# A change to a kernel

A Trainium2 kernel in Tile. Each change is traced through the code before it is run; then its result is given, and at the end why.

## The inputs

From the reference program:

~~~python
D_MODEL = 1024
BATCH = 1
SEQ = 256
DEPTH = 2
GRID_W = 64
CTX_LEN = 256
N_MIXERS = 2
N_HEADS = 16
N_KV_HEADS = 4
HEAD_DIM = D_MODEL // N_HEADS
GROUP = N_HEADS // N_KV_HEADS
Q_DIM = N_HEADS * HEAD_DIM
KV_DIM = N_KV_HEADS * HEAD_DIM
WINDOW = 128
BLOCK = 128
ROPE_THETA = 10000.0
ROPE_QUARTER = HEAD_DIM // 4
CONV_WIDTH = 3
D_FF = 2816
N_MOD = 9
RMS_EPS = 1e-6
NEG_INF = -1e30
HALF_STEP = 0.5
kernel_name = 'hybrid_shortconv_swa_macaron_dit'
_drawn_inputs = setup_inputs
def setup_inputs(seed: int = 0) -> dict:
    key = jax.random.key(seed)
    ks = jax.random.split(key, 16)
    n_conv = (DEPTH + 1) // N_MIXERS
    n_attn = DEPTH // N_MIXERS
    def w(k, shape, fan_in, gain=1.0):
        return gain * fan_in ** -0.5 * jax.random.normal(k, shape, jnp.float32)
    return {
        'x': jax.random.normal(ks[0], (BATCH, SEQ, D_MODEL), jnp.float32),
        'c': jax.random.normal(ks[1], (BATCH, D_MODEL), jnp.float32),
        'ctx': jax.random.normal(ks[2], (BATCH, CTX_LEN, D_MODEL), jnp.float32),
        'c_ctx': jax.random.normal(ks[3], (D_MODEL,), jnp.float32),
        'w_mod': w(ks[4], (DEPTH, D_MODEL, N_MOD * D_MODEL), D_MODEL, 0.5),
        'b_mod': 0.02 * jax.random.normal(ks[5], (DEPTH, N_MOD * D_MODEL), jnp.float32),
        'norm_g': 1.0 + 0.05 * jax.random.normal(ks[6], (DEPTH, 6, D_MODEL), jnp.float32),
        'ffn_w_gu': w(ks[7], (DEPTH, 2, D_MODEL, 2 * D_FF), D_MODEL),
        'ffn_w_down': w(ks[8], (DEPTH, 2, D_FF, D_MODEL), D_FF),
        'conv_w_in': w(ks[9], (n_conv, D_MODEL, 3 * D_MODEL), D_MODEL),
        'conv_w': w(ks[10], (n_conv, CONV_WIDTH, D_MODEL), CONV_WIDTH),
        'conv_w_out': w(ks[11], (n_conv, D_MODEL, D_MODEL), D_MODEL),
        'attn_w_qkv': w(ks[12], (n_attn, D_MODEL, Q_DIM + 2 * KV_DIM), D_MODEL),
        'attn_w_o': w(ks[13], (n_attn, Q_DIM, D_MODEL), Q_DIM),
        'attn_sink': 0.5 * jax.random.normal(ks[14], (n_attn, N_HEADS), jnp.float32),
    }
def setup_inputs(seed=0):
    import zlib
    import numpy as np
    out = dict(_drawn_inputs(seed))
    spreads = {}
    factors = {'attn_sink': 8.0}
    for name, (base, spread) in spreads.items():
        noise = np.random.default_rng([zlib.crc32(name.encode()), seed]).standard_normal(out[name].shape)
        drawn = base * np.exp(spread * noise) if base else spread * noise
        out[name] = __import__('jax').numpy.asarray(drawn.astype(out[name].dtype))
    for name, factor in factors.items():
        out[name] = (out[name] * factor).astype(out[name].dtype)
    return out
~~~

## The kernel

This version passes the check below. Parts that the changes do not touch are left out, as marked.

~~~python
from contextlib import ExitStack
import numpy as np
import concourse.bass as bass
import concourse.bacc as bacc
import concourse.tile as tile
from concourse import mybir
from concourse.bass_utils import run_bass_kernel_spmd
from concourse.masks import make_identity
F32 = mybir.dt.float32
F32R = mybir.dt.float32r
BF16 = mybir.dt.bfloat16
AF = mybir.ActivationFunctionType
ALU = mybir.AluOpType
AX = mybir.AxisListType
P = 128
D = 1024
KT = D // P
S = 256
N = 2 * S
DFF = 2816
FT = DFF // P
CHUNKS = {0: ((0, 7), (7, 14), (14, 22)), 2: ((0, 7), (7, 14), (14, 22)), 3: ((0, 6), (6, 14), (14, 22))}
SEVEN = {3: 4}
POOLED = (3, 4, 5)
HQ, HKV, HD = 16, 4, 64
GRID_W = 64
EPS = 1e-6
SLOT = 8
RING = 8
DOTS = [0, 3, 4, 5]
PAIRS = [1, 2, 6, 7]
ORDER = "ddwxzwdwdwswdwwsddwdss"
START = "c0 d000 d010 c1 d001 r0 d011 s0 r1 p0 s1 r2 p1 n04 d301 n06 n10 r3 n02 n00 n14 r4 d310 h0 t0 d400 r5 . d401 h1 d311 n12 d300 d411 h2 d410 . h3 r6 d500 r7 d510 h4 . t1 d501 d511 . n16 h5 h6 . h7 . . ."
RAW = 6
TAIL = [[[(0, 1), (2, 3), (4, 5), (6, 7)], [(0,), (1,), (2,), (3,), (4,), (5,), (6,), (7,)]], [[(0, 1), (2,), (3,), (4,), (5,), (6,), (7,)], [(0,), (1,), (2,), (3,), (4,), (5,), (6,), (7,)]], [[(0, 1), (2, 3), (4,), (5,), (6,), (7,)], [(0, 1), (2, 3), (4,), (5,), (6,), (7,)]], [[(0, 1), (2, 3), (4,), (5,), (6,), (7,)], [(0,), (1,), (2,), (3,), (4,), (5,), (6,), (7,)]]]
HEADS = [[[], []], [[(0, 1), (2,), (3,)], [(0,), (1,), (2,), (3,)]], [[(0, 1), (2,), (3,)], [(0,), (1,), (2,), (3,)]], [[], []]]
CONV_HEAD = 2
AT_TAIL = [(2.34, 3.97, 15.14, 16.36), (2.26, 3.97, 15.49, 17.43), (2.59, 3.6, 14.42, 17.25), (2.03, 2.96, 12.85, 16.35)]
AT_HEAD = [(2.1, 4.38, 12.64, 12.75), (3.64, 4.86, 13.86, 15.27), (3.45, 5.01, 14.82, 16.43), (1.54, 2.67, 12.39, 14.05)]
NMODS = (7, 6, 15)
PACE = 1
QUERIES = [(0, 1), (2, 3), (4,), (5,)]
LATE = 16
TURN = 3
SPARE = (0, 1, 0, 1, 0)
ATT = "s0 q6 s0 q7 x0 p s1 p s1 t00 x1 s2 r0 t01 t02 r1 s2 t03 v00 s3 v01 t10 t11 v02 s3 t12 v03 t13 v10 v11 t20 v12 s4 t21 v20 s4 v13 t22 t23 s5 t30 v21 s5 t31 v22 v30 v23 t32 t33 s6 t40 v31 s6 t41 v40 v32 o000 o001 t42 v41 v33 t43 o002 s7 t50 t51 o003 v50 v42 v43 s7 t52 t60 o010 v51 t53 t61 v52 v60 o011 t62 v53 t70 v61 t71 v62 t72 v70 t63 o012 v71 v63 t73 o013 v72 v73 o100 o101 o102 o103"
EXPT = 1
SCALE = "VAAG"
POOL = {0, 256, 2, 3, 1, 259, 260, 263, 264, 147, 148, 155, 156, 163, 165, 169, 170, 173, 176, 177, 178, 179, 54, 56, 58, 60, 61, 64, 68, 71, 72, 78, 91, 92, 94, 95, 223, 97, 99, 230, 103, 104, 233, 106, 235, 108, 236, 240, 114, 243, 245, 246, 247, 248, 249, 255}
X = slice(0, S)
Z = slice(S, N)
ALL = slice(0, N)
MODS = [(0, 1, 1), (0, 0, 1), (0, 2, 1), (0, 4, 1), (0, 3, 1), (0, 5, 1), (0, 7, 1), (0, 6, 1), (0, 8, 1),
        (1, 1, 1), (1, 0, 1), (1, 2, 1), (1, 4, 1), (1, 3, 1), (1, 5, 0), (1, 7, 0), (1, 6, 0), (1, 8, 0)]
def q_perm():
    heads = []
    for t in range(8):
        p, j = divmod(t, 4)
        heads += [8 * p + j, 8 * p + 4 + j]
    return np.concatenate([np.arange(h * HD, (h + 1) * HD) for h in heads])
def tiles_of(w):
    k, m = w.shape
    return w.reshape(k // P, P, m // P, P).transpose(2, 0, 1, 3)
def slots_of(seq):
    n = seq.shape[0]
    return seq.reshape(n // SLOT, SLOT, P, P).transpose(0, 2, 1, 3).reshape(n // SLOT, P, SLOT * P)
def halves_of(w):
    k = w.shape[0] // P
    return w.reshape(k // 2, 2, P, 2, 512).transpose(3, 0, 2, 1, 4).reshape(k, P, D)
def ffn_slots(w_gu, w_down, chunks, seven=FT):
    gu = tiles_of(w_gu)
    dn = tiles_of(w_down)
    out = []
    for a, b in chunks:
        c = min(max(a, seven), b)
        if a < c:
            out.append(slots_of(np.stack([gu[a:c], gu[FT + a:FT + c]], 1).reshape(-1, P, P)))
        for m in range(c, b, 2):
            for f, k in ((FT, 0), (0, 0), (0, 4), (FT, 4)):
                out.append(slots_of(gu[f + m:f + m + 2, k:k + 4].reshape(-1, P, P)))
        out.append(slots_of(dn[:, a:b].reshape(-1, P, P)))
    return out
def lay_out(i):
    f = np.float32
    w = []
    w += ffn_slots(i["ffn_w_gu"][0, 0], i["ffn_w_down"][0, 0], CHUNKS[0])
    w[0][:4] = slots_of(w[0][:4].reshape(4, P, KT, P).transpose(2, 0, 1, 3).reshape(-1, P, P))
    ci = tiles_of(i["conv_w_in"][0]).reshape(3, 8, KT, P, P)
    w.append(slots_of(ci[[1, 2, 0]].transpose(1, 0, 2, 3, 4).reshape(-1, P, P)))
    w.append(slots_of(tiles_of(i["conv_w_out"][0]).reshape(-1, P, P)))
    w += ffn_slots(i["ffn_w_gu"][0, 1], i["ffn_w_down"][0, 1], CHUNKS[2])
    w += ffn_slots(i["ffn_w_gu"][1, 0], i["ffn_w_down"][1, 0], CHUNKS[3], SEVEN[3])
    qkv = i["attn_w_qkv"][0]
    pm = q_perm()
    q = slots_of(tiles_of(qkv[:, pm]).reshape(-1, P, P))
    v = qkv[:, D + 256:].reshape(2, 4, P, 256).transpose(0, 2, 1, 3).reshape(2, P, 1024)
    w += [q[:6], slots_of(tiles_of(qkv[:, D:D + 256]).reshape(-1, P, P)), v, q[6:]]
    w.append(halves_of(i["attn_w_o"][0][pm]))
    gu = tiles_of(i["ffn_w_gu"][1, 1]).reshape(2, FT, KT, P, P)
    w.append(slots_of(gu.transpose(1, 0, 2, 3, 4).reshape(-1, P, P)))
    w.append(halves_of(i["ffn_w_down"][1, 1]))
    wst = np.concatenate(w, 0)
    wm = i["w_mod"].reshape(2, D, 9, D).transpose(0, 2, 3, 1)
    wm = np.stack([wm[l, c] for l, c, _ in MODS]).reshape(len(MODS), KT, P, D)
    front = wm[:2].copy()
    wm[0] = front[:, DOTS].transpose(1, 0, 2, 3).reshape(KT, P, D)
    wide = front[:, PAIRS].reshape(2, 2, 2, P, KT, P).transpose(1, 4, 5, 0, 2, 3).reshape(2, 4, 2, P, 512)
    wm[1] = wide.transpose(0, 1, 3, 2, 4).reshape(KT, P, D)
    bm = i["b_mod"].reshape(2, 9, KT, P)
    bm = np.stack([bm[l, c] for l, c, _ in MODS]).transpose(2, 0, 1)
    ng = i["norm_g"].reshape(12, KT, P).transpose(2, 0, 1)
    cw = i["conv_w"][0].reshape(3, KT, P).transpose(2, 0, 1)
    xz = np.concatenate([i["x"][0], i["ctx"][0]], 0).reshape(N, KT, P).transpose(2, 1, 0)
    d = np.arange(HD)
    axis, half, quar = d // 32, (d // 16) % 2, d % 16
    tok = np.arange(S)
    inv = f(10000.0) ** (-(np.arange(16, dtype=f)) / f(16))
    pos = np.stack([(tok // GRID_W).astype(f), (tok % GRID_W).astype(f)])
    ang = pos[axis] * inv[quar][:, None]
    cos = np.tile(np.cos(ang), (2, 1)).astype(f)
    sin = np.tile(np.sin(ang), (2, 1)).astype(f)
    rot = np.zeros((P, P), f)
    for o in range(P):
        if half[o % HD] == 0:
            rot[o + 16, o] = -1.0
        else:
            rot[o - 16, o] = 1.0
    a = np.arange(P)
    m0 = np.where(a[None, :] <= a[:, None], 0.0, -1e30).astype(f)
    m1 = np.where(a[:, None] <= a[None, :], 0.0, -1e30).astype(f)
    cst = np.concatenate([cos, sin, cos * f(HD ** -0.5), sin * f(HD ** -0.5), rot, m0, m1], 1)
    cc = np.stack([i["c"].reshape(D), i["c_ctx"].reshape(D)])
    cp = cc.reshape(2, KT, P).transpose(2, 1, 0)
    vec = np.concatenate([cp.reshape(P, -1), bm.reshape(P, -1), ng.reshape(P, -1), cw.reshape(P, -1)], 1)
    arrays = dict(xz=xz, wst=wst, wmd=wm.reshape(-1, P, D), vec=vec, cst=cst, cc=cc.reshape(1, 2 * D),
                  snk=i["attn_sink"].reshape(1, HQ))
    return {k: np.ascontiguousarray(a) for k, a in arrays.items()}
CUTS = [(0, slice(0, 512)), (1, slice(0, 512)), (1, slice(0, S)), (1, slice(S, 512))]
class Kernel:
    def __init__(self, ctx, tc, a):
        self.tc, self.nc, self.a = tc, tc.nc, a
        nc = self.nc
        ent = ctx.enter_context
        self.cp = ent(tc.tile_pool(name="cp", bufs=1))
        self.ring = ent(tc.tile_pool(name="ring", bufs=RING))
        self.wk = ent(tc.tile_pool(name="wk", bufs=2))
        self.ps = ent(tc.tile_pool(name="ps", bufs=4, space=bass.MemoryType.PSUM))
        self.st = ent(tc.tile_pool(name="st", bufs=2, space=bass.MemoryType.PSUM))
        self.ut = ent(tc.tile_pool(name="ut", bufs=2, space=bass.MemoryType.PSUM))
        self.slot_at = 0
        self.slots = {}
        self.mod_at = 0
        self.mods = {}
        self.mod_due = None
        self.all_raw = 1 << 30
        self.late = ()
        cp = self.cp
        crow = []
        for v in range(2):
            t = self.ring.tile([1, D], F32, name="crow", tag="raw", bufs=RAW)
            nc.sync.dma_start(out=t, in_=a["cc"][:, v * D:(v + 1) * D])
            crow.append(t)
        nvec = a["vec"].shape[1]
        self.vec = cp.tile([P, nvec], F32, name="vec")
        nc.sync.dma_start(out=self.vec, in_=a["vec"])
        n0 = 2 * KT
        nb = n0 + len(MODS) * KT
        self.bm = lambda m: self.vec[:, n0 + m * KT:n0 + (m + 1) * KT]
        self.g = lambda l, j: self.vec[:, nb + (6 * l + j) * KT:nb + (6 * l + j + 1) * KT]
        self.cw = lambda j, m: self.vec[:, nb + 96 + j * KT + m:nb + 96 + j * KT + m + 1]
        self.xra = cp.tile([P, KT, N], F32, name="xr")
        self.xr = [self.xra[:, k] for k in range(KT)]
        self.one = cp.tile([P, 1], F32, name="one")
        nc.gpsimd.memset(self.one, 1.0)
        self.mean = cp.tile([P, 1], F32, name="mean")
        nc.gpsimd.memset(self.mean, 1.0 / D)
        self.mhalf = cp.tile([P, 2], F32, name="mhalf")
        nc.gpsimd.memset(self.mhalf, -0.5)
        self.ident = cp.tile([P, P], F32, name="ident")
        make_identity(nc, self.ident)
        self.sp = cp.tile([P, KT, 2], F32, name="sp")
        nc.scalar.activation(self.sp.rearrange("p k v -> p (k v)"), self.vec[:, 0:n0], AF.Silu)
        self.sc = [cp.tile([P, D], F32, name=f"sc{v}", tag=f"sc{v}") for v in range(2)]
        self.crow = crow
    def silu_rows(self, v):
        nc = self.nc
        for q in range(2):
            b = self.bank()
            nc.tensor.matmul(b, self.one[0:1, :].to_broadcast([1, P]), self.crow[v][:, q * 512:(q + 1) * 512], start=True, stop=True)
            nc.scalar.activation(self.sc[v][:, q * 512:(q + 1) * 512], b, AF.Silu)
    def load(self):
        nc, s = self.nc, self.slot_at
        spare = s >= self.all_raw and SPARE[s % 5] and not self.no_wmd[0] <= s < self.no_wmd[1]
        self.slot_at += 1
        raw = self.ring.tile([P, SLOT * P], F32, name="raw", **(dict(tag="wmd", bufs=2) if spare else dict(tag="raw", bufs=RAW)))
        sub = nc.gpsimd if s in POOL else nc.vector
        dma = nc.sync.dma_start(out=raw, in_=self.a["wst"][s])
        if s < 12:
            self.keep(dma)
        hi = self.ring.tile([P, SLOT * P], F32R, name="whi", tag="whi")
        lo = self.ring.tile([P, SLOT * P], F32R, name="wlo", tag="wlo")
        nc.scalar.activation(hi, raw, AF.Copy)
        d = sub.tensor_tensor(lo, raw, hi.bitcast(F32), ALU.subtract)
        if s in self.late:
            self.keep(d)
        return hi, lo
    def raw(self, s):
        assert s == self.slot_at, (s, self.slot_at)
        self.slot_at += 1
        raw = self.ring.tile([P, SLOT * P], F32, name="raw", tag="raw", bufs=RAW)
        self.nc.sync.dma_start(out=raw, in_=self.a["wst"][s])
        return raw
    def split(self, src, sub=None):
        hi = self.ring.tile([P, SLOT * P], F32R, name="whi", tag="whi")
        lo = self.ring.tile([P, SLOT * P], F32R, name="wlo", tag="wlo")
        self.nc.scalar.activation(hi, src, AF.Copy)
        (sub or self.nc.vector).tensor_tensor(lo, src, hi.bitcast(F32), ALU.subtract)
        return hi, lo
    def wslot(self, s):
        if s not in self.slots:
            assert s == self.slot_at, (s, self.slot_at)
            self.slots = {q: v for q, v in self.slots.items() if q > s - 12}
            self.slots[s] = self.load()
        return self.slots[s]
    def wtile(self, base, i):
        if base == 0 and i < 4 * KT:
            i = i % KT * 4 + i // KT
        s, j = divmod(i, SLOT)
        hi, lo = self.wslot(base + s)
        return hi[:, j * P:(j + 1) * P], lo[:, j * P:(j + 1) * P]
    def mod_fetch(self):
        m, j = divmod(self.mod_at, KT)
        self.mod_at += 1
        wt = self.ring.tile([P, D], F32, name="wmd", tag="wmd", bufs=2)
        self.nc.sync.dma_start(out=wt, in_=self.a["wmd"][m * KT + j])
        self.mod_due = (m, j, wt)
    def mod_step(self, last=False):
        nc = self.nc
        due = self.mod_due
        self.mod_due = None
        if not last:
            self.mod_fetch()
        if due is None:
            return
        m, j, wt = due
        l, c, both = MODS[m]
        if j == 0:
            self.mods[l, c] = [self.cp.tile([P, KT], F32, name=f"mod{l}_{c}_{v}") for v in range(1 + both)]
# ... lines 249 to 258 left out
    def dot(self, wt, v, b, out):
        junk = self.wk.tile([P, D], BF16, name="junk", tag="junk", bufs=1)
        self.keep(self.nc.vector.tensor_tensor_reduce(junk, wt, self.sc[v], 1.0, b, ALU.mult, ALU.add, out))
    def keep(self, inst):
        self.tc.stamp_issue_order_token(inst.ins, "kept")
    def mods_until(self, n):
        while self.mod_at < n * KT:
            self.mod_step()
        if self.mod_due is not None:
            self.mod_step(True)
    def rms_of(self, parts, keep=lambda i: i):
        nc = self.nc
        prb = self.st.tile([P, 512], F32, name="prb", tag="st")
# ... lines 272 to 276 left out
        ms = self.wk.tile([P, 2], F32, name="ms", tag="ms")
        keep(nc.vector.tensor_scalar(ms, pst, EPS, None, ALU.add))
        r = self.wk.tile([P, 2], F32, name="rr", tag="rr")
        nc.gpsimd.tensor_tensor(r, ms, self.mhalf, ALU.pow)
        return prb, r
    def spread(self, prb, r):
        for t in range(2):
            self.nc.tensor.transpose(prb[:, t * P:(t + 1) * P], r[:, t:t + 1].to_broadcast([P, P]), self.ident)
        return prb[:, :S]
    def half_bank(self):
        return self.ut.tile([P, 512], F32, name="ut", tag="ut")[:, :S]
    def new_h(self):
        self.h = [(self.cp.tile([P, N], F32R, name=f"hh{k}", tag=f"hh{k}"),
                   self.cp.tile([P, N], F32R, name=f"hl{k}", tag=f"hl{k}")) for k in range(KT)]
    def norms(self, v, y, parts, nxt):
# ... lines 292 to 297 left out
        for k in range(0, KT, 2):
            u = self.ut.tile([P, 512], F32, name="ut", tag="ut").rearrange("p (a s) -> p a s", a=2)
# ... lines 300 to 302 left out
            if k == 0:
                acc = sq = self.wk.tile([P, 2, S], F32, name="acc", tag="junk", bufs=1)
            else:
                sq = self.wk.tile([P, 2, S], F32, name="sq", tag="sq")
# ... lines 307 to 324 left out
    @staticmethod
    def weave(works, chain=None, at=()):
        at, t = list(at), 0.0
        for w in works:
            for us in w:
                t += us
                while at and t >= at[0]:
                    at.pop(0)
                    next(chain, None)
        for _ in chain or ():
            pass
    def groups(self, jobs, sl, rhs, base):
        nc = self.nc
        n = sl.stop - sl.start
        last = len(rhs) - 1
        for i, (rhi, rlo) in enumerate(rhs):
            for pt, w in jobs:
                whi, wlo = self.wtile(base, w + i)
                nc.tensor.matmul(pt[:, :n], whi, rhi[:, sl], start=i == 0, stop=False)
                nc.tensor.matmul(pt[:, :n], wlo, rhi[:, sl], start=False, stop=False)
                nc.tensor.matmul(pt[:, :n], whi, rlo[:, sl], start=False, stop=i == last)
            yield 3 * len(jobs) * n / 2350
    def bank(self):
        return self.ps.tile([P, 512], F32, name="mm", tag="mm")
    def hilo(self, pair, sl, src, sub=None, keep=False):
        hi, lo = pair
        self.nc.scalar.activation(hi[:, sl], src, AF.Copy)
        i = (sub or self.nc.vector).tensor_tensor(lo[:, sl], src, hi[:, sl].bitcast(F32), ALU.subtract)
        if keep:
            self.keep(i)
    def new_act(self, n):
        return [(self.cp.tile([P, N], F32R, name=f"ah{k}", tag=f"ah{k}"),
                 self.cp.tile([P, N], F32R, name=f"al{k}", tag=f"al{k}")) for k in range(n)]
    def new_y(self):
        return self.cp.tile([P, KT, N], F32, name="y", tag="y")
    def gate_up(self, sl, base, ms, act):
        nc = self.nc
        n = sl.stop - sl.start
        banks = [self.bank() for _ in range(2 * len(ms))]
        tiles = [(2 * m + q) * KT for m in ms for q in range(2)]
        if len(ms) == 1 and sl is ALL:
            for b, w in zip(banks, tiles):
                yield from self.groups([(b, w)], sl, self.h, base)
        else:
            for w in tiles:
                self.wtile(base, w)
            yield from self.groups(list(zip(banks, tiles)), sl, self.h, base)
        for i, m in enumerate(ms):
            pg, pu = banks[2 * i:2 * i + 2]
            sg = self.wk.tile([P, N], F32, name="sg", tag="tmp", bufs=4)
            nc.scalar.activation(sg[:, :n], pg[:, :n], AF.Silu)
            pr = self.wk.tile([P, N], F32, name="pr", tag="tmp", bufs=4)
            self.keep(nc.vector.tensor_mul(pr[:, :n], pu[:, :n], sg[:, :n]))
            self.hilo(act[m], sl, pr[:, :n], keep=True)
    def forms(self):
        nc, ring = self.nc, self.ring
        hf = self.cp.tile([P, KT, N], F32, name="hf", tag="y")
        for k in (4, 0, 5, 1, 6, 2, 7, 3):
            hi, lo = (t.bitcast(F32) for t in self.h[k])
            (nc.gpsimd if k % 4 in (1, 3) else nc.vector).tensor_tensor(hf[:, k], hi, lo, ALU.add)
        fx, fz, bx, bz = (hf[:, k:k + 4, h] for k in (0, 4) for h in (X, Z))
        tiles = [[ring.tile([P, 4, S], F32R, name="tf", tag=t) for t in ("whi", "wlo")] for _ in range(3)]
        front = [[t[:, Z] for t in self.h[k]] for k in range(4)]
        nc.vector.tensor_tensor(fx, fx, fz, ALU.subtract)
        nc.vector.tensor_tensor(fz, bz, fz, ALU.subtract)
        nc.scalar.activation(tiles[0][0], fz, AF.Copy)
        nc.vector.tensor_tensor(tiles[0][1], fz, tiles[0][0].bitcast(F32), ALU.subtract)
        nc.vector.scalar_tensor_tensor(bz, fx, -1.0, bz, ALU.mult, ALU.subtract)
        nc.scalar.activation(tiles[1][0], bz, AF.Copy)
        nc.vector.tensor_tensor(tiles[1][1], bz, tiles[1][0].bitcast(F32), ALU.subtract)
        for k, (hi, lo) in enumerate(front):
            nc.scalar.activation(hi, fx[:, k], AF.Copy)
            nc.vector.tensor_tensor(lo, fx[:, k], hi.bitcast(F32), ALU.subtract)
        nc.vector.scalar_tensor_tensor(bx, bz, -1.0, bx, ALU.mult, ALU.subtract)
        nc.scalar.activation(tiles[2][0], bx, AF.Copy)
        nc.vector.tensor_tensor(tiles[2][1], bx, tiles[2][0].bitcast(F32), ALU.subtract)
        t3, t2, t4 = ([(hi[:, k], lo[:, k]) for k in range(4)] for hi, lo in tiles)
        b11, b21, b22 = ([(hi[:, h], lo[:, h]) for hi, lo in self.h[k:k + 4]] for k, h in ((0, X), (4, X), (4, Z)))
        return b11, t3, t2, b21, [tuple(f) for f in front], t4, b22
    def pair(self, s, forms, act):
        nc = self.nc
        b11, t3, t2, b21, t1, t4, b22 = forms
        gp = lambda i: nc.gpsimd if i in POOLED else None
        def product(bank, w, rhs, first=False):
            hi, lo = w
            for m in range(2):
                out = bank[:, m * S:(m + 1) * S]
                for k in range(4):
                    c = slice((4 * m + k) * P, (4 * m + k + 1) * P)
                    rh, rl = rhs[k]
                    mm = lambda w, r, start=False, stop=False: nc.tensor.matmul(out, w, r, start=start, stop=stop, skip_group_check=True)
                    mm(hi[:, c], rh, start=first and m == 0 and k == 0)
                    mm(lo[:, c], rh)
                    mm(hi[:, c], rl, stop=k == 3)
        tmp = lambda name, tag, **kw: self.wk.tile([P, N], F32, name=name, tag=tag, **kw)
        a11 = self.raw(s)
        w = self.split(a11, gp(0))
        ba = self.bank()
        product(ba, w, b11, True)
        yield
        up = tmp("up", "tmp", bufs=4)
        nc.scalar.activation(up, ba, AF.Copy)
        a21 = self.raw(s + 1)
        s3 = self.ring.tile([P, SLOT * P], F32, name="raw", tag="raw", bufs=RAW)
        nc.vector.tensor_add(s3, a11, a21)
        w = self.split(s3, gp(1))
        a22 = self.raw(s + 2)
        nc.vector.tensor_add(a21, a21, a22)
        bb = self.bank()
        product(bb, w, t3, True)
        gz = tmp("gz", "tmp", bufs=4)
        nc.scalar.activation(gz, bb, AF.Copy)
        nc.vector.tensor_add(a11, a21, a11)
        w = self.split(a11, gp(2))
        product(ba, w, t2)
        gx = tmp("gx", "sq")
        nc.scalar.activation(gx, ba, AF.Copy)
        a12 = self.raw(s + 3)
        w = self.split(a12, gp(3))
        bc = self.bank()
        product(bc, w, b21, True)
        nc.vector.tensor_add(up, up, bc)
        w = self.split(a21, gp(4))
        product(ba, w, t1)
        nc.vector.tensor_add(gz, gz, ba)
        nc.scalar.activation(gz, gz, AF.Silu, scale=-1.0)
        w = self.split(a22, gp(5))
        product(bb, w, t4)
        nc.vector.tensor_add(gx, gx, bb)
        nc.scalar.activation(gx, gx, AF.Silu, scale=-1.0)
        nc.vector.tensor_add(a12, a11, a12)
        w = self.split(a12, gp(6))
        yield
        product(ba, w, b22)
        nc.vector.tensor_mul(up, up, gx)
        nc.vector.tensor_mul(gz, gz, ba)
        for m in range(2):
            c = slice(m * S, (m + 1) * S)
            for t, h in ((up, X), (gz, Z)):
                hi, lo = act[m]
                nc.scalar.activation(hi[:, h], t[:, c], AF.Copy)
                nc.vector.tensor_tensor(lo[:, h], t[:, c], hi[:, h].bitcast(F32), ALU.subtract)
    def project(self, sl, base, ms, nk, act, y, part, fin=None):
        banks = [self.bank() for _ in ms]
        assert len(act) == nk
        for m in ms:
            self.wtile(base, m * nk + nk - 1)
        yield from self.groups([(p, m * nk) for p, m in zip(banks, ms)], sl, act, base)
        for p, m in zip(banks, ms):
            self.projected(sl, p, m, y, part, fin)
    def projected(self, sl, p, m, y, part, fin):
        nc = self.nc
        n = sl.stop - sl.start
        ym = y[:, m, sl]
        if part in ("first", "only"):
            nc.scalar.activation(ym, p[:, :n], AF.Copy)
        else:
            self.keep(nc.vector.tensor_add(ym, ym, p[:, :n]))
        if part in ("last", "only"):
            parts, coef = fin
            if m == 0:
                parts.append(self.wk.tile([P, S], F32, name="accy", tag="accy0" if sl is X else "accy1", bufs=1))
                sq = parts[0]
            else:
                sq = self.wk.tile([P, S], F32, name="sqy", tag="sqy")
            nc.scalar.activation(sq, ym, AF.Square)
            if m > 0:
                nc.gpsimd.tensor_tensor(parts[0], parts[0], sq, ALU.add)
            nc.scalar.activation(ym, ym, AF.Copy, scale=coef[:, m:m + 1])
    def tail(self, l, j, base, nk, act, y, part, nxt):
        coef = self.mods[l, 3 * j + 2]
        parts = [[], []]
        self.new_h()
        works = [[self.project(sl, base, ms, nk, act, y, part, (parts[v], coef[v])) for ms in TAIL[3 * l + j][v]]
                 for v, sl in enumerate((X, Z))]
        self.weave(works[0])
        self.weave(works[1], self.norms(0, y, parts[0], nxt), AT_TAIL[3 * l + j])
        return self.norms(1, y, parts[1], nxt)
    def pacer(self, nmods, njobs):
        todo = nmods * KT - self.mod_at
        state = [0, 0]
        def pace(weight=1):
            state[0] += weight
            while state[1] < min(todo, -(-todo * state[0] // njobs)):
                self.mod_step()
                state[1] += 1
        return pace
    def ffn(self, l, j, nxt, nmods, pending):
        base = self.slot_at if pending else 0
        m0 = sum(map(len, HEADS[3 * l + j - 1][0])) if pending else 2
        pace = self.pacer(nmods, PACE * (22 - m0) + 16)
        forms = None
        for ci, (a, b) in enumerate(CHUNKS[3 * l + j]):
            nk = b - a
            if ci == 0 and not pending:
                start = self.start()
                next(start)
            act = self.new_act(nk)
            if ci > 0:
                m0 = 0
            elif pending:
                self.weave([self.gate_up(X, base, ms, act) for ms in HEADS[3 * l + j - 1][0]], pending, AT_HEAD[3 * l + j - 1])
                self.weave([self.gate_up(Z, base, ms, act) for ms in HEADS[3 * l + j - 1][1]])
            else:
                for _ in self.gate_up(ALL, base, range(m0), act):
                    next(start, None)
            seven = SEVEN.get(3 * l + j, FT) - a
            for m in range(m0, min(nk, seven)):
                self.weave([self.gate_up(ALL, base, [m], act)])
                pace(PACE)
            if seven < nk and forms is None:
                forms = self.forms()
            last = None
            for m in range(max(m0, seven), nk, 2):
                p = self.pair(base + 2 * m, forms, act[m:m + 2])
                next(p)
                for _ in last or ():
                    pass
                next(p)
                last = p
                pace(2 * PACE)
            for _ in last or ():
                pass
            base += 2 * nk
            y = y if ci else self.new_y()
            part = ("first", "mid", "last")[ci]
            if ci < 2:
                for m in range(KT):
                    self.weave([self.project(ALL, base, [m], nk, act, y, part)])
                    pace()
            else:
                self.mods_until(nmods)
                rest = self.tail(l, j, base, nk, act, y, part, nxt)
            base += nk
        return rest
    def row(self, coef, q, out):
        pt = self.st.tile([P, 512], F32, name="rt", tag="st")
        for j in range(4):
            k = 4 * q + j
            self.nc.tensor.transpose(pt[:, j * P:(j + 1) * P], coef[:, k:k + 1].to_broadcast([P, P]), self.ident)
        self.nc.scalar.activation(out, pt.rearrange("p (a s) -> p a s", a=2), AF.Copy)
    def token_major(self, b):
        self.xt[b] = [self.cp.tile([P, 512], F32, name="xt", tag=f"hh{4 + 2 * b + n}") for n in range(2)]
        for n in range(2):
            pt = self.st.tile([P, 512], F32, name="xp", tag="st")
            for j in range(4):
                self.nc.tensor.transpose(pt[:, j * P:(j + 1) * P], self.xr[4 * n + j][:, b * P:(b + 1) * P], self.ident)
            self.nc.vector.tensor_copy(self.xt[b][n], pt)
    def mean_square(self, src, ss, n):
        junk = self.wk.tile([P, 512], F32, name="sqt", tag="junk", bufs=1)
        self.nc.scalar.activation(junk[:, :src.shape[1]], src, AF.Square, scale=D ** -0.5, accum_out=ss[:, n:n + 1])
    def inv_rms(self, ss, keep=lambda i: i):
        ms = self.wk.tile([P, 1], F32, name="ms", tag="ms")
        keep(self.nc.vector.scalar_tensor_tensor(ms, ss[:, 0:1], EPS, ss[:, 1:2], ALU.add, ALU.add))
        if ss.shape[1] == 3:
            keep(self.nc.vector.tensor_add(ms, ms, ss[:, 2:3]))
        r = self.wk.tile([P, 1], F32, name="rr", tag="rr")
        self.nc.gpsimd.tensor_tensor(r, ms, self.mhalf[:, 0:1], ALU.pow)
        return r
    def part_of(self, n, bank, row, ss, y, keep=lambda i: i):
        self.mean_square(bank, ss, n)
        r = self.inv_rms(ss, keep) if n == 1 else None
        keep(self.nc.vector.tensor_mul(y.rearrange("p (a s) -> p a s", a=2), bank.rearrange("p (a s) -> p a s", a=2), row[n]))
        return r
    def last_part(self, product, banks, row, ss, y, keep=lambda i: i):
        for q in range(2):
            c = slice(q * S, (q + 1) * S)
            bank = banks[q][:, :S]
            product(bank, c)
            self.mean_square(bank, ss, 1 + q)
            if q == 1:
                r = self.inv_rms(ss, keep)
            keep(self.nc.vector.tensor_mul(y[:, c], bank, row[1][:, q]))
        return r
    def conv(self, l, nxt, nmods, pending):
        nc = self.nc
        base = self.slot_at
        act = self.new_act(KT)
        y = self.new_y()
        pace = self.pacer(nmods, KT - CONV_HEAD)
        def mix(sl, m, cg, u, b):
            n = sl.stop - sl.start
            nh = n // S
            cs = self.wk.tile([P, N], F32, name="sg", tag="tmp", bufs=4)
            nc.scalar.activation(cs[:, :n], cg[:, :n], AF.Copy)
            cu = self.wk.tile([P, nh, S + 2], F32, name="cu", tag="sq" if nh == 2 else "sqy")
            nc.vector.memset(cu[:, :, 0:S + 2:S + 1], 0.0)
            v3 = lambda t: t[:, :n].rearrange("p (h s) -> p h s", h=nh)
            nc.vector.tensor_mul(cu[:, :, 1:S + 1], v3(u), v3(cs))
            t = self.wk.tile([P, N], F32, name="pr", tag="tmp", bufs=4)
            nc.scalar.activation(v3(t), cu[:, :, 0:S], AF.Identity, scale=self.cw(0, m))
            nc.vector.scalar_tensor_tensor(v3(t), cu[:, :, 1:S + 1], self.cw(1, m), v3(t), ALU.mult, ALU.add)
            nc.vector.scalar_tensor_tensor(v3(t), cu[:, :, 2:S + 2], self.cw(2, m), v3(t), ALU.mult, ALU.add)
            nc.vector.tensor_mul(t[:, :n], b[:, :n], t[:, :n])
            self.hilo(act[m], sl, t[:, :n])
        def channel(sl, m):
            ps = [self.bank() for _ in range(3)]
            jobs = [(p, (3 * m + q) * KT) for q, p in enumerate(ps)]
            if sl is ALL:
                for q in jobs:
                    yield from self.groups([q], sl, self.h, base)
            else:
                for _, w in jobs:
                    self.wtile(base, w)
                yield from self.groups(jobs, sl, self.h, base)
            mix(sl, m, *ps)
        m0 = CONV_HEAD
        self.weave([channel(X, m) for m in range(m0)], pending, AT_HEAD[0])
        self.weave([channel(Z, m) for m in range(m0)])
        for m in range(m0, KT):
            self.weave([channel(ALL, m)])
            pace()
        base += 3 * KT
        self.mods_until(nmods)
        return self.tail(l, 1, base, KT, act, y, "only", nxt)
    def attention(self, pending):
        nc, cp, wk = self.nc, self.cp, self.wk
        base = self.slot_at
        act = [(cp.tile([P, N], F32R, name=f"ah{k}", tag=f"ah{k}"),
                cp.tile([P, N], F32R, name=f"al{k}", tag=f"al{k}")) for k in range(KT)]
        rt = self.ring.tile([P, 4, S], F32, name="rtab", tag="raw", bufs=RAW)
        nc.sync.dma_start(out=rt, in_=self.a["cst"][:, :4 * S].rearrange("p (a s) -> p a s", a=4))
        rtab = [rt[:, 0:2], rt[:, 2:4]]
        msk = wk.tile([P, 3 * P], F32, name="msk", tag="junk", bufs=1)
        nc.scalar.dma_start(out=msk, in_=self.a["cst"][:, 4 * S:])
        rot = wk.tile([P, P], F32, name="rot", tag="tmp", bufs=4)
        nc.scalar.activation(rot, msk[:, 0:P], AF.Copy)
        mib = wk.tile([P, 3 * P], BF16, name="mib", tag="tmp", bufs=4)
        mkb, idb = mib[:, :2 * P], mib[:, 2 * P:]
        nc.vector.tensor_copy(mkb, msk[:, P:])
        nc.vector.tensor_copy(idb, self.ident)
        snk = cp.tile([P, HQ], F32, name="snk")
        nc.scalar.dma_start(out=snk, in_=self.a["snk"].partition_broadcast(P))
        kt = []
        for i in range(2):
            t = cp.tile([P, 2, N], F32R, name="kt", tag=f"sc{i}")
            kt.append((t[:, 0], t[:, 1]))
        def rope(p, pair, tab):
            if next(odd) % 2:
                t, u = (wk.tile([P, S], F32, name=n, tag="sqy") for n in ("t1", "t3"))
            else:
                t, u = (lambda w: (w[:, 0], w[:, 1]))(wk.tile([P, 2, S], F32, name="t1", tag="tmp", bufs=4))
            nc.scalar.activation(t, p[:, X], AF.Copy)
            nc.gpsimd.tensor_tensor(u, t, tab[:, 0], ALU.mult)
            yield
            pr = self.bank()
            nc.tensor.matmul(pr[:, X], rot, t, start=True, stop=True)
            t2 = wk.tile([P, S], F32, name="t2", tag="accy0", bufs=1)
            nc.vector.tensor_mul(t2, pr[:, X], tab[:, 1])
            nc.gpsimd.tensor_tensor(u, u, t2, ALU.add)
            self.hilo(pair, X, u)
        self.all_raw = base
        self.no_wmd = (base + 10, base + 20)
        turning, odd = [], iter(range(1 << 30))
        def project(ts, sl, first, done):
            banks = [self.bank() for _ in ts]
            for i in range(len(ts)):
                self.wtile(base, (first + i) * KT)
            for i, us in enumerate(self.groups([(b, (first + j) * KT) for j, b in enumerate(banks)], sl, self.h, base)):
                if i == TURN and turning:
                    next(turning.pop(0), None)
                yield us
            for t, b in zip(ts, banks):
                done(t, b)
        def query(ts, first):
            def done(t, b):
                turning.append(rope(b, act[t], rtab[1]))
                next(turning[-1])
            return project(ts, X, first, done)
        def keyx(ts, first):
            def done(t, b):
                turning.append(rope(b, kt[t], rtab[0]))
                next(turning[-1])
            return project(ts, X, first, done)
        def keyz(ts, first):
            return project(ts, Z, first, lambda t, b: self.hilo(kt[t], Z, b[:, :S]))
# ... lines 701 to 703 left out
        while turning:
            next(turning.pop(0), None)
        base += 8
        vt = cp.tile([P, 2, 4, HKV, P], F32R, name="vt", tag="y")
# ... lines 708 to 713 left out
        for t in range(4):
# ... lines 715 to 725 left out
            if t == EXPT:
                nc.scalar.activation(wk.tile([P, 1], F32, name="tb", bufs=1), self.one, AF.Exp, scale=dh.bitcast(F32)[:, 0, 0:1])
# ... lines 728 to 730 left out
        def scores(i):
            p2, qb, jp = units[i]
            m4, s4, n4, es, r4 = (wk.tile([P, 4], F32, name=n, tag=n, bufs=3) for n in ("m4", "s4", "n4", "es", "r4"))
            pe = [None] * 4
            if i % 3 == 1:
                spare = [self.ring.tile([P, 2, 2, S], F32, name="pe", tag="wmd", bufs=2) for _ in range(2)]
            rows = [slice(e * HD, (e + 1) * HD) for e in range(2)]
            qs = slice(qb * P, (qb + 1) * P)
            for jj in range(2):
# ... lines 740 to 746 left out
                for e in range(2):
# ... lines 748 to 753 left out
                    elif i % 3 == 2:
                        pe[c] = cp.tile([P, 2, S], F32, name="pe", tag=f"hh{c}")
# ... lines 756 to 766 left out
            for c in range(4):
                if SCALE[c] == "A":
                    nc.scalar.activation(pe[c], pe[c], AF.Copy, scale=r4[:, c:c + 1])
                else:
                    eng = nc.gpsimd if SCALE[c] == "G" else nc.vector
                    eng.tensor_scalar(pe[c], pe[c], r4[:, c:c + 1], None, ALU.mult)
            soft[i] = pe
            turned[i] = []
            yield
        def turn(i, kc):
            pe = soft[i]
            tp = self.ut.tile([P, 512], F32, name="tp", tag="ut")
            for c in range(4):
                nc.tensor.transpose(tp[:, c * P:(c + 1) * P], pe[c][:, kc // 2, kc % 2 * P:(kc % 2 + 1) * P], self.ident)
            q = 2 * kc
            th = cp.tile([P, 512], F32R, name="th", tag=f"hl{q}")
            tl = cp.tile([P, 512], F32R, name="tl", tag=f"hl{q + 1}")
            self.hilo((th, tl), ALL, tp)
            turned[i].append((th, tl))
        def values(i, kc):
            p2, qb, jp = units[i]
            if kc == 0:
                po[i] = self.st.tile([P, 512], F32, name="po", tag="st")[:, :S]
# ... lines 790 to 801 left out
        base_o = base + 2
        def out(b, n, bank, part=None):
            for k in range(KT) if part is None else range(2 * part, 2 * part + 2):
                wh, wl = (w[:, k % 2 * 512:(k % 2 + 1) * 512] for w in self.wslot(base_o + 4 * n + k // 2))
                oh, ol = (w[:, S + b * P:S + (b + 1) * P] for w in act[k])
                nc.tensor.matmul(bank, oh, wh, start=k == 0, stop=False)
                nc.tensor.matmul(bank, oh, wl, start=False, stop=False)
                nc.tensor.matmul(bank, ol, wh, start=False, stop=k == KT - 1)
        st = wk.tile([P, 8], F32, name="ss", bufs=1)
        ss = [[st[:, 4 * b + 2 * i:4 * b + 2 * i + 2] for i in range(2)] for b in range(2)]
        ys = {}
        def out_part(b, n, bank, keep=lambda i: i):
            ys[b, n] = wk.tile([P, 512], F32, name="yt", tag="sq")
            return self.part_of(n, bank, rows[0], ss[b][0], ys[b, n], keep)
        def residual(b, r, keep=lambda i: i):
            for n in range(2):
                x = self.xt[b][n]
                keep(nc.vector.scalar_tensor_tensor(x, ys[b, n], r, x, ALU.mult, ALU.add))
                self.mean_square(x, ss[b][1], n)
            r = self.inv_rms(ss[b][1], keep)
            dg = wk.tile([P, P], F32, name="dgx", tag="sqy")
            keep(nc.vector.tensor_scalar(dg, self.ident, r, None, ALU.mult))
            return dg
        def modulate(dgs):
            a, sh = self.mods[1, 7][0], self.mods[1, 6][0]
            pts = [(self.ut, self.st)[q % 2].tile([P, 2, S], F32, name="hp", tag=("ut", "st")[q % 2]) for q in range(4)]
# ... lines 828 to 833 left out
            for k in range(KT):
# ... lines 835 to 837 left out
                u = wk.tile([P, S], F32, name="u", tag="sqy")
# ... lines 839 to 841 left out
        def late_query(t):
            self.weave([query((t,), t - 6)])
        def rope_step():
            if turning:
                next(turning.pop(0), None)
        def row(j):
            self.row(self.mods[1, (5, 8)[j // 2]][0], j % 2, rows[j // 2][j % 2])
        def out_step(b, n, part):
            if part == 0:
                banks[b, n] = self.bank()
            out(b, n, banks[b, n], part)
            if part == 3:
                r = out_part(b, n, banks[b, n])
                if n == 1:
                    dgs.append(residual(b, r))
# ... lines 857 to 862 left out
        hs = [cp.tile([P, N], F32R, name="h4", tag=f"hl{k}") for k in range(KT)]
# ... lines 864 to 877 left out
    def last_ffn(self, base, row):
        nc, cp, wk = self.nc, self.cp, self.wk
        act = []
        for m in range(FT):
            if m < 20:
                t = cp.tile([P, N], F32R, name="a4", tag=f"ah{m}" if m < 8 else f"al{m - 8}" if m < 16 else f"hh{m - 16}")
                act.append((t[:, :S], t[:, S:]))
            else:
                t = cp.tile([P, 2, S], F32R, name="a4", tag=f"sc{m - 20}")
                act.append((t[:, 0], t[:, 1]))
        yt = cp.tile([P, 2, 2, 512], F32, name="yt", tag="y")
# ... lines 889 to 891 left out
        st = wk.tile([P, 5], F32, name="ss", bufs=1)
        ss = [st[:, 0:2], st[:, 2:5]]
        def product(k, n, b, bank, c=slice(0, 512)):
            s = base + n * FT // 2 + k // 2
            wh, wl = (w[:, k % 2 * 512:(k % 2 + 1) * 512][:, c] for w in self.wslot(s))
            oh, ol = (w[:, b * P:(b + 1) * P] for w in act[k])
            nc.tensor.matmul(bank, oh, wh, start=k == 0, stop=False)
            nc.tensor.matmul(bank, oh, wl, start=False, stop=False)
            nc.tensor.matmul(bank, ol, wh, start=False, stop=k == FT - 1)
        def finish(b, r, cuts):
            for i, (n, c) in enumerate(cuts):
                x = self.xt[b][n][:, c]
                y = yt[:, b, n, c]
                if i < 2:
                    nc.vector.scalar_tensor_tensor(x, y, r, x, ALU.mult, ALU.add)
                else:
                    nc.scalar.activation(y, y, AF.Copy, scale=r)
                    nc.gpsimd.tensor_tensor(x, x, y, ALU.add)
                nc.sync.dma_start(out=self.a["out"][b * P:(b + 1) * P, n * 512 + c.start:n * 512 + c.stop], in_=x)
# ... lines 911 to 917 left out
        quarters = [self.bank(), self.st.tile([P, 512], F32, name="lb", tag="st")]
# ... lines 919 to 926 left out
        def rest(bank, c):
            for k in range(LATE, FT):
                product(k, 1, 1, bank, c)
        finish(1, self.last_part(rest, quarters, row, ss[1], yt[:, 1, 1]), CUTS[:1] + CUTS[2:])
    def start(self):
        nc = self.nc
        xn = self.new_y()
        b1 = self.cp.tile([P, KT, 1], F32, name="b1")
        nc.vector.tensor_scalar(b1[:, :, 0], self.bm(0), 1.0, None, ALU.add)
        sca = self.cp.tile([P, KT, 2], F32, name="sca")
        shi = self.cp.tile([P, KT, 2], F32, name="shi")
        self.new_h()
        def fetch(i, tag, bufs):
            wt = self.ring.tile([P, D], F32, name="wmd", tag=tag, bufs=bufs)
            self.keep(nc.sync.dma_start(out=wt, in_=self.a["wmd"][i]))
            return wt
        def fetch_late(i):
            for j in range(2):
                wt = self.cp.tile([P, 512], F32, name="wmq", tag=f"a{'hl'[j]}{i}")
                self.keep(nc.sync.dma_start(out=wt, in_=self.a["wmd"][KT + i, :, j * 512:(j + 1) * 512]))
                yield wt
# ... lines 948 to 967 left out
        def stats(v):
            h = (X, Z)[v]
            sq = [self.cp.tile([P, 2, S], F32, name="sq0", tag=f"a{'hl'[v]}{i}") for i in range(4)]
            for i in range(4):
                nc.scalar.activation(sq[i], self.xra[:, 2 * i:2 * i + 2, h], AF.Square)
            for i, q in ((0, 1), (2, 3), (0, 2)):
                keep(dve.tensor_add(sq[i], sq[i], sq[q]))
            keep(dve.tensor_add(sq[0][:, 0], sq[0][:, 0], sq[0][:, 1]))
            root[v] = self.rms_of([sq[0][:, 0]], keep)
        def spread(v):
            r = self.spread(*root[v])
            root[v] = r.rearrange("p (a s) -> p a s", a=1).to_broadcast([P, 2, S])
        def norm(v, k):
            h = (X, Z)[v]
            keep(dve.tensor_mul(xn[:, k:k + 2, h], self.xra[:, k:k + 2, h], root[v]))
        sums = {}
        def rows(a, b):
            for i in range(a, b):
                if i % KT == 0:
                    sums[i // KT] = self.ut.tile([P, 512], F32, name="ws", tag="ut")
                nc.tensor.matmul(sums[i // KT][0:2, :], self.sp[:, i % KT], wide[i], start=i % KT == 0,
                                 stop=i % KT == KT - 1)
        def turn(p):
            row = self.wk.tile([2, N], F32, name="row", tag="tmp", bufs=4)
            nc.scalar.activation(row, sums[p][0:2, :], AF.Copy)
            pt = self.st.tile([P, 512], F32, name="pt", tag="st")
# ... lines 994 to 1002 left out
        def dot(k, i, v):
            t, b = ((sca, b1[:, k]), (shi, self.bm(1)[:, k:k + 1]))[i]
            self.dot(dots[2 * DOTS.index(k) + i], v, b, t[:, k, v:v + 1])
            if i == 0:
                keep(dve.tensor_mul(t[:, k, v:v + 1], t[:, k, v:v + 1], self.g(0, 0)[:, k:k + 1]))
        def h(k):
            t = self.wk.tile([P, N], F32, name="sq", tag="sq")
            for v, sl in enumerate((X, Z)):
                nc.scalar.activation(t[:, sl], xn[:, k, sl], AF.Identity, scale=sca[:, k, v:v + 1],
                                     bias=shi[:, k, v:v + 1])
            self.hilo(self.h[k], ALL, t, keep=True)
# ... lines 1014 to 1021 left out
    def build(self):
        p = self.ffn(0, 0, (0, 1), NMODS[0], None)
        p = self.conv(0, (0, 2), NMODS[1], p)
        p = self.ffn(0, 2, (1, 0), NMODS[2], p)
        p = self.ffn(1, 0, (1, 1), 18, p)
        self.last_ffn(*self.attention(p))
        assert self.slot_at == self.a["wst"].shape[0], self.slot_at
        assert self.mod_at == len(MODS) * KT
def build(nc, shapes):
    a = {n: nc.dram_tensor("in_" + n, s, F32, kind="ExternalInput").ap() for n, s in shapes.items()}
    a["out"] = nc.dram_tensor("out_y", (S, D), F32, kind="ExternalOutput").ap()
    with tile.TileContext(nc, schedule_with_timeline_sim=True) as tc, ExitStack() as ctx:
        ctx.enter_context(tc.manual_schedule(engines={mybir.EngineType.PE}))
        Kernel(ctx, tc, a).build()
def kernel(**inputs):
    arrays = lay_out({k: np.asarray(v) for k, v in inputs.items()})
    nc = bacc.Bacc("TRN2", target_bir_lowering=False, num_devices=1, dynamic_dma_scratch_size=1024)
    build(nc, {n: v.shape for n, v in arrays.items()})
    r = run_bass_kernel_spmd(nc, [{"in_" + n: v for n, v in arrays.items()}], core_ids=[0])
    y = r.results[0]["out_y"]
    return y.reshape(1, S, D)
~~~

## The check

Each version is built for the chip and then run in the instruction-level simulator with its race detector on. The run must end, and the outputs must be finite and agree with the reference within bounds. A version can fail by a data race, a semaphore race, a deadlock, NaN or inf, wrong values, a read of memory that it has not written, or a refusal by the build. The simulator fills memory that was never written with NaN and refuses most reads of bytes that still belong to an earlier tile. Tile gives a tile its slot at its first write; tiles of one tag take their slots in the order in which the code first writes them, while other ready work may be reordered; a deadlock over slots is found when the kernel is built.

## Change 1, to the kernel above

~~~diff
--- before.py
+++ after.py
@@ -19,8 +19,8 @@
 N = 2 * S
 DFF = 2816
 FT = DFF // P
-CHUNKS = {0: ((0, 7), (7, 14), (14, 22)), 2: ((0, 7), (7, 14), (14, 22)), 3: ((0, 6), (6, 14), (14, 22))}
-SEVEN = {3: 4}
+CHUNKS = {0: ((0, 6), (6, 14), (14, 22)), 2: ((0, 6), (6, 14), (14, 22)), 3: ((0, 6), (6, 14), (14, 22))}
+SEVEN = {0: 6, 2: 4, 3: 4}
 POOLED = (3, 4, 5)
 HQ, HKV, HD = 16, 4, 64
 GRID_W = 64
@@ -83,12 +83,12 @@
 def lay_out(i):
     f = np.float32
     w = []
-    w += ffn_slots(i["ffn_w_gu"][0, 0], i["ffn_w_down"][0, 0], CHUNKS[0])
+    w += ffn_slots(i["ffn_w_gu"][0, 0], i["ffn_w_down"][0, 0], CHUNKS[0], SEVEN[0])
     w[0][:4] = slots_of(w[0][:4].reshape(4, P, KT, P).transpose(2, 0, 1, 3).reshape(-1, P, P))
     ci = tiles_of(i["conv_w_in"][0]).reshape(3, 8, KT, P, P)
     w.append(slots_of(ci[[1, 2, 0]].transpose(1, 0, 2, 3, 4).reshape(-1, P, P)))
     w.append(slots_of(tiles_of(i["conv_w_out"][0]).reshape(-1, P, P)))
-    w += ffn_slots(i["ffn_w_gu"][0, 1], i["ffn_w_down"][0, 1], CHUNKS[2])
+    w += ffn_slots(i["ffn_w_gu"][0, 1], i["ffn_w_down"][0, 1], CHUNKS[2], SEVEN[2])
     w += ffn_slots(i["ffn_w_gu"][1, 0], i["ffn_w_down"][1, 0], CHUNKS[3], SEVEN[3])
     qkv = i["attn_w_qkv"][0]
     pm = q_perm()
~~~

### Trace

1. The diff, in order.
   - `CHUNKS[0]` and `CHUNKS[2]` change from (0,7),(7,14),(14,22) to (0,6),(6,14),(14,22). Touched: slot counts per chunk, `new_act(nk)`, the bases.
   - `SEVEN` gains 0: 6 and 2: 4. Blocks 0 and 2 now reach `forms()` and `pair()`. Touched: pool tags "y", "whi", "wlo", "raw", "tmp" and "sq", the "mm" PSUM banks and the Z halves of `self.h`.
   - `lay_out` passes `SEVEN[0]` and `SEVEN[2]`, so the DRAM order of `wst` changes for those blocks.

2. Does the host layout match the reading order? Block 0:
   - Chunk (0,6): c = min(max(0,6),6) = 6, so 6·2·8 = 96 tiles = 12 slots, with no pair slots. Down: 8·6 = 48 tiles = 6 slots.
   - Chunk (6,14): c = 6, so `a < c` is false. There are four pairs of 4 slots (16), then 8 down slots.
   - Chunk (14,22): likewise 16 + 8.

   The kernel advances `base += 2 * nk` and then `base += nk`, giving 12 + 6, 16 + 8, 16 + 8: 66 in all, as the old 21 + 21 + 24. The reshuffle `w[0][:4]` acts on the first of 12 slots and matches `i < 4 * KT` in `wtile`. The layout agrees.

3. Block 2: does the head overlap the pairs? `HEADS[1][0]` holds (0,1),(2,),(3,), so m0 = 4. `seven` = 4 − 0 = 4, the single loop is empty, and pairs run over m = 4. The layout gives c = 4: 8 slots of singles, 4 pair slots, 6 down slots. `self.raw(s)` receives base + 2·4 = base + 8, the next slot. The order holds.

4. Pacing in block 0: `pacer(nmods, 22 - 2 + 16)` expects 36. Singles m = 2..5 give 4, eight pairs give 2 each (16), and the projections of chunks 0 and 1 give 16. The sum is 36, so nothing is left over.

5. Who owns tag "y" when `forms()` runs? It allocates `hf = self.cp.tile([P, KT, N], F32, name="hf", tag="y")`, and `new_y` uses the same pool and tag. The pool is `tc.tile_pool(name="cp", bufs=1)`: one slot.
   - Block 2, chunk 0: `seven < nk` is 4 < 6, so `forms()` comes before `y = y if ci else self.new_y()`. The earlier conv `y` has been drained by then: `pending` is run to its end by the head's `weave`. `hf` is last read inside `forms()`, so the new `y` follows it. This block closes.
   - Block 0, chunk 0: `seven` = 6 − 0 = 6 and nk = 6, so `if seven < nk and forms is None` is false. No `forms()` here. The chunk's end then creates `y` and projects with part "first": `nc.scalar.activation(ym, p[:, :n], AF.Copy)` writes it, which takes the slot.
   - Block 0, chunk 1: `seven` = 6 − 6 = 0, nk = 8, forms is None. Now `forms()` runs and `hf` wants the slot, while `y` is still that chunk's accumulator.

6. Could `y` be finished by then? In chunk 1, part is "mid", and `projected` runs `self.keep(nc.vector.tensor_add(ym, ym, p[:, :n]))` on the same `y`, because `y if ci` keeps the old tile. Chunk 2 adds again and the tail reads it for the norm. The release of `y` therefore waits for accesses written after `forms()`.

7. Does that make a cycle? The first write of `hf` is `tensor_tensor(hf[:, k], hi, lo, ALU.add)` with k = 4. It needs the slot of `y`, hence the "mid" and "last" adds on `y`. Those adds read a bank filled by `groups` from `act`, and chunk 1's `act` is written only by `pair`, whose products take `forms`: `t3`, `t2`, `t1` and `t4` come out of `hf`. So `hf` waits for `y` to be released, and `y` cannot be released until `hf` has been used. No reordering breaks data dependences in a ring, and a second slot does not exist.

8. Remaining places. `forms()` overwrites `self.h[k][:, Z]` for k < 4, but chunk 0's `gate_up` reads of those halves are written earlier, and no later `gate_up` runs in block 0 (`min(nk, seven)` is 0, then negative in chunk 2). In chunk 2 `forms` is not None, so it is not rebuilt. `pair` opens each bank with `start` only on its first matmul, clearing the bank's bits, and later columns overwrite: the rule the Trainium skill's PSUM page gives for groups sharing a bank.

9. Weighing: layout, pacing and block 2 hold. The one fault is the single "y" slot in block 0, chunk 1, and it is certain on every schedule, since the circle is made of data dependences and a one-slot tag. Slot cycles are found at the build, before any value exists. The forecast is a deadlock.

Verdict before the run: it deadlocks (chance of passing: 3 in 100).

### Result

The version deadlocked.

~~~text
DeadlockException: Deadlock detected!
Tile raw_1410 (needed by I-1411, InstDMACopy from kernel.py::211) is waiting for a slot of tag 'raw' (without tag= or offset=, a tile's tag is its name) of pool 'ring' (bufs=6); all of that tag's slots are held by raw_1126, raw_1159, raw_1161, raw_1167, raw_1228, raw_1343.
Tile hf_1093 (needed by I-1096, InstTensorTensor from kernel.py::384) is waiting for a slot of tag 'y' of pool 'cp' (bufs=1); all of that tag's slots are held by y_800.
Tile wmd_2210 (needed by I-2211, InstDMACopy from kernel.py::235) is waiting for a slot of tag 'wmd' (without tag= or offset=, a tile's tag is its name) of pool 'ring' (bufs=2); all of that tag's slots are held by wmd_2098, wmd_2170.
If the tiles on a line above must be live at the same time, raise bufs= for their tag or give some of them another tag.
  line 1039, in kernel: build(nc, {n: v.shape for n, v in arrays.items()})
  line 1033, in build: with tile.TileContext(nc, schedule_with_timeline_sim=True) as tc, ExitStack() as ctx:
~~~

## Trying a fix

Steps 5 to 7 found this: `hf_1093` waits for tag 'y' (bufs=1), held by `y_800`. The 'raw' and 'wmd' lines likely queue behind it. `SEVEN[0] = 6` equals chunk 0's nk, postponing `forms()`; 4 builds it before `new_y()`, as in blocks 2 and 3.

~~~diff
--- before.py
+++ after.py
@@ -21,5 +21,5 @@
 FT = DFF // P
 CHUNKS = {0: ((0, 6), (6, 14), (14, 22)), 2: ((0, 6), (6, 14), (14, 22)), 3: ((0, 6), (6, 14), (14, 22))}
-SEVEN = {0: 6, 2: 4, 3: 4}
+SEVEN = {0: 4, 2: 4, 3: 4}
 POOLED = (3, 4, 5)
 HQ, HKV, HD = 16, 4, 64
~~~

`hf` now follows only `xn`, whose readers in `start` do not need it, and `y` follows `hf`. Host and kernel both get 8 single slots, 4 pair slots and 6 down slots, and `w[0][:4]` still covers tiles below 32. Pacing is 2 + 18 + 16 = 36. The remaining risks are rounding from pair products in three blocks, and a slot or order wait in left-out lines; both look smaller than the cured cycle. Chance of passing: 83 in 100.

The patched version passed the check.

The run confirms that no slot cycle remains and that the outputs, with pair products in all three blocks, stay within the bounds; the patched version was not run on a chip. The patch cures the fault by reordering lifetimes. It gives up `gate_up` for m = 4 and 5, which become a pair, and with it the `if s < 12` stamp on slots 8 to 11. A separate tag for `hf` would need 16 KiB more per partition, which the pools here do not leave; no run tried that. That `start` is done with `xn` rests partly on left-out lines.

## Why change 1 failed

The rule comes from the pool: a tag with `bufs=1` serves one live tile, so a temporary that shares it has to be finished before the long-lived tile's first write, or begin after that tile's last use. Before the change, block 0 had no entry in `SEVEN`; `FT` took its place, `seven < nk` was false in every chunk, and `hf` was never made there. Block 3, with `seven` 4 and `nk` 6, already built `forms()` in chunk 0, ahead of `new_y()`.

On a chip. The build stops while the instructions are being ordered, so no program exists and nothing reaches a chip.

On a chip. The build stops while the instructions are being ordered, so no program exists and nothing reaches a chip.

The trace in hindsight. The forecast was right. Step 5 decided it, with the two chunk tests 6 < 6 and 0 < 8; steps 6 and 7 closed the circle. Step 2's "the first of 12 slots" is loose, since `w[0][:4]` takes the first four. Recounted: 18 + 24 + 24 = 66 slots, 4 + 16 + 16 = 36 paces, `HEADS[1][0]` names four tiles, and `base + 8` is the first pair slot. Step 5's claim that the conv `y` is drained rests partly on `norms`, some of whose lines are left out; the printed `for _ in chain or ()` does run `pending` to its end. The trace did not forecast the stalls on tags 'raw' and 'wmd'. The patched version keeps the new chunks and block 2 as they were, and its pass supports them; block 0's split at 6 was replaced.

To carry over. When a chunk boundary or threshold moves in a kernel that builds a temporary lazily, run the triggering condition for each chunk, equality included, and check which live tile then holds the temporary's single-slot tag.
